# A change to a kernel

A Trainium2 kernel in raw Bass. Each change is traced through the code before it is run; then its result is given, and at the end why.

## The inputs

From the reference program:

~~~python
D_MODEL = 1024
BATCH = 1
SEQ = 256
DEPTH = 2
HEAD_DIM = 64
EPS = 1e-6
SWA_Q_HEADS = 8
SWA_KV_HEADS = 2
SWA_GROUP = SWA_Q_HEADS // SWA_KV_HEADS
WINDOW = 128
BLOCK = 128
SWA_WIDTH = SWA_Q_HEADS * HEAD_DIM
KV_WIDTH = SWA_KV_HEADS * HEAD_DIM
SSM_WIDTH = D_MODEL // 2
SSM_GROUP_CH = 16
SSM_GROUPS = SSM_WIDTH // SSM_GROUP_CH
SSM_STATE = 64
DT_MIN = 0.001
DT_MAX = 0.1
EVEN_IN = SWA_WIDTH + 2 * KV_WIDTH + SSM_WIDTH
EVEN_MIX = SWA_WIDTH + SSM_WIDTH
SB_HEADS = D_MODEL // HEAD_DIM
SB_WIDTH = SB_HEADS * HEAD_DIM
SB_BLOCK = 128
D_FF = -(-8 * D_MODEL // (3 * 256)) * 256
N_EVEN = (DEPTH + 1) // 2
N_ODD = DEPTH // 2
DEPTH_2 = 1
GLA_HEADS = 4
GLA_DK = 64
GLA_DV = 128
GLA_LOWRANK = 16
GLA_TAU = 16.0
GLA_CHUNK = 64
MOBA_HEADS = 8
MOBA_DH = 64
MOBA_BLOCK = 256
MOBA_TOPK = 3
MOBA_QCHUNK = 128
REL_BUCKETS = 32
REL_MAX_DIST = 128
MEM_LEN = 256
MEM_HEADS = 4
MEM_DH = 128
N_GROUPS = 4
EXPERTS_PER_GROUP = 8
N_EXPERTS = N_GROUPS * EXPERTS_PER_GROUP
def setup_inputs(seed=0):
    out = dict(first_inputs(seed))
    for name, value in second_inputs(seed + 1).items():
        if name != "x":
            out[name + "_2"] = value
    return out
def setup_inputs(seed=0):
    import zlib
    import numpy as np
    out = dict(_drawn_inputs(seed))
    spreads = {}
    factors = {'even_norm': 3.682,
     'q_norm': 5.761,
     'k_norm': 8.0,
     'sinks': 4.31,
     'ssm_a_re': 56.502,
     'ssm_c_im': 2.692,
     'ssm_b_glu': 8.0,
     'odd_norm': 2.729,
     'g_mem_2': 8.0,
     'g_mix_2': 3.109,
     'b_alpha_2': 3.601,
     'g_gla_head_2': 3.69,
     'g_cross_2': 8.0,
     'b_router_group_2': 28.896,
     'b_router_expert_2': 57.288,
     'g_final_2': 8.057,
     'g_moe_2': 8.0,
     'w_router_group_2': 2.77,
     'w_router_expert_2': 2.835}
    for name, (base, spread) in spreads.items():
        noise = np.random.default_rng([zlib.crc32(name.encode()), seed]).standard_normal(out[name].shape)
        drawn = base * np.exp(spread * noise) if base else spread * noise
        out[name] = __import__('jax').numpy.asarray(drawn.astype(out[name].dtype))
    for name, factor in factors.items():
        out[name] = (out[name] * factor).astype(out[name].dtype)
    return out
~~~

## The kernel

This version passes the check below. Parts that the changes do not touch are left out, as marked.

~~~python
from contextlib import ExitStack
import math
import numpy as np
import concourse.bass as bass
from concourse import mybir
F32 = mybir.dt.float32
F32R = mybir.dt.float32r
I32 = mybir.dt.int32
U32 = mybir.dt.uint32
ALU = mybir.AluOpType
ACT = mybir.ActivationFunctionType
AX = mybir.AxisListType
P = 128
T = 256
D = 1024
KT = D // P
# ... lines 17 to 31 left out
UNIT = 256
FFN_UNITS = D_FF // UNIT
SLOTS = 32
TEAM = P // SLOTS
TEAMS = N_EXPERTS // TEAM
TEAM_PIECES = TEAM * 6
# ... lines 38 to 57 left out
TILE_PLAN = ([("cols", ["v"]), ("norm0", VA * 2), ("u", ["a"] * 2), ("kv", ["a"]), ("q", ["a"] * 2),
# ... lines 59 to 76 left out
        TILE_COUNT[_name] = _i + 1
        TILE_WHO.append(_w)
ROW_NORM = {0: 0, 1: 8, 2: 16, 3: 24, 4: 32, 6: 40, 7: 48, 5: 56}
# ... lines 80 to 85 stand in the diff
    exact = REL_BUCKETS // 2
    nf = np.maximum(n, 1).astype(np.float32)
    large = exact + (np.log(nf / exact) / math.log(REL_MAX_DIST / exact) * (REL_BUCKETS - exact)).astype(np.int32)
# ... lines 89 to 92 left out
        self.engine, self.sem, self.count = engine, sem, 0
# ... lines 94 to 99 left out
def build(nc, a, out):
    with ExitStack() as ctx:
        def sb(name, shape, dt=F32):
            return ctx.enter_context(nc.sbuf_tensor(name, shape, dt))
# ... lines 104 to 107 left out
        def sem(name):
            return ctx.enter_context(nc.semaphore(name))
        ring_byte = next_byte()
        ring = sb("ring", [P, RING, PIECE])
        X = sb("X", [P, 2, D])
        XN = sb("XN", [P, 2, D])
        HT_byte = next_byte()
# ... lines 115 to 121 stand in the diff
        scan_chunks = sb("scan_chunks", [P, T])
        causal = sb("causal", [P, P], I32)
        one = sb("one", [P, 1])
        iota8 = sb("iota8", [P, 8])
        sinks = sb("sinks_b", [P, 16])
        router_b = sb("router_b", [P, 36])
        router_w = sb("router_w", [P, KT, 36])
# ... lines 129 to 134 stand in the diff
        ssm = sb("ssm", [P, 24, 16])
        ARENA = 16900
        arena_byte = next_byte()
        arena = sb("arena", [P, ARENA])
        def at(first, *shape):
            n = int(np.prod(shape))
            assert first + n <= ARENA
            v = arena[:, first:first + n]
            if len(shape) == 2:
                return v.rearrange("p (a b) -> p a b", a=shape[0])
            if len(shape) == 3:
                return v.rearrange("p (a b c) -> p a b c", a=shape[0], b=shape[1])
            return v
        rows = arena[0:ROWS, 12160:12288]
        Ec, Es = at(0, 16, T), at(4096, 16, T)
        scr = at(8192, 16, T)
        uT = at(12288, 4, T)
        qkv = at(13312, 2, 768)
        Bre, Bim, Cre, Cim = (at(14848 + 512 * i, 4, P) for i in range(4))
        braw = at(15872, 2, 256)
# ... lines 155 to 162 left out
        oq, ok, ov = at(0, 8, T), at(2048, 8, T), at(4096, 2, D)
        S1, A1, R1 = at(6144, 8, 384), at(9216, 8, 384), at(12288, 8, 384)
        g_q, g_k, g_v, g_r = at(0, 2, T), at(512, 2, T), at(1024, 2, 512), at(2048, 2, 512)
        m_q, m_k, m_v = at(3072, 4, T), at(4096, 4, T), at(5120, 2, 512)
        g_la, g_b, g_d1, g_d2 = at(6144, 2, T), at(6656, 2, T), at(7168, 2, T), at(7680, 2, T)
        g_x = [at(8192 + 512 * i, 2, T) for i in range(4)]
        g_kl, g_att, g_st, g_o = at(10240, 2, T), at(10752, 2, 4, P), at(11776, 2, 3, P), at(12544, 2, 4, P)
        g_gain = at(13568, 512)
        alrT = at(14080, T)
        S2, PT2 = at(6144, 8, 384), at(9216, 8, 384)
        g_osq = at(14336, 2, 4, P)
        sig = [at(c, 2, T) for c in (15360, 15872, 0, 512, 1024, 1536, 2048, 2560)]
        ptmp = at(10240, 2, 512)
        mem_raw = at(12288, 2, D)
        HTm = at(7168, KT, T)
        c_q, c_k, c_v, S3, PT3 = at(0, 4, T), at(1024, 4, T), at(2048, 2, 512), at(3072, 4, 512), at(5120, 4, 512)
        GE, GH, HB = at(8192, 2, 512), at(9216, 2, 512), at(10240, 2, 512)
        piece_hi = sb_over("piece_hi", [P, 4, PIECE], arena_byte, 0)
        piece_lo = [sb_over(f"piece_lo{i}", [P, PIECE], ring_byte, PIECE * i) for i in range(RING)]
        HT_hi, HT_lo = sb_over("HT_hi", [P, KT, T], arena_byte, 13312), sb_over("HT_lo", [P, KT, T], HT_byte, 0)
        HB_hi, HB_lo = (sb_over("HB_hi", [P, 2, 512], arena_byte, 15360),
# ... lines 184 to 190 stand in the diff
        rounds_i = need[:, 15:16].bitcast(I32)
        gfin = at(12288, D)
        rt = at(14848, 256)
        BT = XN[:, :, :].rearrange("p a (h k) -> p (a h) k", k=T)
        ps = ctx.enter_context(nc.psum_tensor("ps", [P, 8, 512], F32))
        bias_dram = nc.dram_tensor("bias_rows", (8, P, 384), F32, kind="Internal").ap()
        loaded = [sem(f"slot{i}_loaded") for i in range(RING)]
        piece_used = sem("piece_used")
        x_loaded, mem_loaded = sem("x_loaded"), sem("mem_loaded")
        rows_loaded, ssm_loaded, misc_loaded = sem("rows_loaded"), sem("ssm_loaded"), sem("misc_loaded")
        b_loaded = sem("b_loaded")
# ... lines 202 to 207 stand in the diff
        mean_sq, normed = sem("mean_square_ready"), sem("normed_ready")
        head_sq = sem("head_square_ready")
        mix_full, residual = sem("mix_full"), sem("residual_ready")
# ... lines 211 to 230 left out
        rt_arg, rt_exp, rt_w = sem("router_args"), sem("router_exp"), sem("route_w_ready")
        moe_consts, ranked = sem("moe_constants"), sem("ranks_and_rounds_ready")
        m_step, m_sel, m_round = sem("moe_vector_step"), sem("slots_chosen"), sem("ranks_lowered")
# ... lines 234 to 240 stand in the diff
        fin = sem("final_ready")
        v_order, a_order, g_order = sem("vector_order"), sem("scalar_order"), sem("gpsimd_order")
        def full_count(name, i):
# ... lines 244 to 247 left out
        def bank(name, i):
            return ps[:, TILE_NO[(name, i)] % 4, :]
        def open_tile(pe, name, i):
            n = TILE_NO[(name, i)]
            if n >= 4:
                pe.wait_ge(emptied[TILE_WHO[n - 4]], TILE_WHO[:n - 3].count(TILE_WHO[n - 4]))
# ... lines 254 to 257 left out
        def wait_emptied(eng, name, i):
            who, n = emptied_count(name, i)
            eng.wait_ge(emptied[who], n)
# ... lines 261 to 264 left out
        def over_teams(eng, first, team, lower=None):
# ... lines 266 to 273 left out
            rounds = eng.value_load(rounds_i[0:1, :], min_val=1, max_val=T // SLOTS)
# ... lines 275 to 282 left out
        def _(sp):
            def load(k, src, t=0, it=None):
                if k == RING - 4:
                    sp.wait_ge(bank_full, full_count("swa_o", 1))
                if k >= RING:
                    need = k - RING + 1
                    sp.wait_ge(piece_used, need if it is None else it * RING + need)
# ... lines 290 to 304 left out
            def ffn(name, layer):
                base = FIRST_PIECE[name]
                wg = a["ffn_w_gate"][layer].rearrange("(k p) n -> p k n", p=P)
                wu = a["ffn_w_up"][layer].rearrange("(k p) n -> p k n", p=P)
                wd = a["ffn_w_down"][layer].rearrange("(j k p) n -> j p k n", p=P, k=2)
                load(base, wg[:, :, 0:UNIT])
                load(base + 1, wu[:, :, 0:UNIT])
                for u in (1, 2):
                    load(base + 3 * u - 1, wg[:, :, u * UNIT:(u + 1) * UNIT])
                    load(base + 3 * u, wu[:, :, u * UNIT:(u + 1) * UNIT])
                    load(base + 3 * u + 1, wd[u - 1])
                with sp.Fori(0, (FFN_UNITS - 3) // 4) as it:
                    for i in range(4):
                        k = base + 3 * (3 + i) - 1
                        load(k, wg[:, :, bass.ds(it * (4 * UNIT) + (3 + i) * UNIT, UNIT)], it=it)
                        load(k + 1, wu[:, :, bass.ds(it * (4 * UNIT) + (3 + i) * UNIT, UNIT)], it=it)
                        load(k + 2, a["ffn_w_down"][layer][bass.ds(it * (4 * UNIT) + (2 + i) * UNIT, UNIT), :]
                             .rearrange("(k p) n -> p k n", p=P), it=it)
                load(base + 3 * FFN_UNITS - 1, wd[FFN_UNITS - 1])
            def moe():
                base = FIRST_PIECE["moe"]
                wg = a["w_exp_gate_2"][0].rearrange("e d f -> (e d) f")
                wu = a["w_exp_up_2"][0].rearrange("e d f -> (e d) f")
                wd = a["w_exp_down_2"][0].rearrange("e f n -> (e f) n")
                def team(g, it, look):
                    k = base
                    def put(src):
                        nonlocal k
                        sp.wait_ge(piece_used, g * TEAM_PIECES + (k - RING + 1))
# ... lines 334 to 348 stand in the diff
            group("u", w0, 768, 2)
            sp.wait_ge(rows_loaded, 16 * ROW_LOADS)
            sp.wait_ge(s_ops, 1)
# ... lines 352 to 370 left out
            for half in range(2):
                for i, name in enumerate(("odd_q", "odd_k", "odd_v")):
                    group(f"{name}{half}", a["odd_w_in"][0], D * i + 512 * half, 2)
# ... lines 374 to 387 left out
            for tb in range(2):
                sp.wait_ge(fin, tb + 1)
                sp.dma_start(out[0, tb * P:(tb + 1) * P, :], XN[:, tb, :]).then_inc(out_stored, 16)
            sp.wait_ge(out_stored, 32)
        @block.gpsimd
        def _(pool):
            o = Order(pool, g_order)
            o.mark(pool.memset(ident[:, :], 0.0))
# ... lines 396 to 406 left out
            pool.affine_select(out=ident[:, :], in_=ident[:, :], compare_op=ALU.not_equal, fill=1.0, base=0,
# ... lines 408 to 430 left out
            for j in range(STATE_TILES):
# ... lines 432 to 435 left out
                    pool.wait_ge(s_y, j - 1)
                for n, (x, y) in enumerate(((gre, Ec), (gim, Es), (gre, Es), (gim, Ec))):
# ... lines 438 to 443 stand in the diff
                .then_inc(bias_loaded, 16)
            pool.dma_start(g_gain, a["g_gla_head_2"][0].rearrange("h v -> (h v)").partition_broadcast(P))\
# ... lines 446 to 453 left out
            pool.iota(slot_no, [[0, TEAM], [1, SLOTS]], base=0, channel_multiplier=0,
# ... lines 455 to 457 left out
        def _(act):
            o = Order(act, a_order)
            row_loads = [(ROW_NORM[0], a["even_norm"][0]), (ROW_NORM[1], a["ffn_norm"][0]),
                         (ROW_NORM[2], a["odd_norm"][0]), (ROW_NORM[3], a["ffn_norm"][1]),
                         (ROW_NORM[4], a["g_mix_2"][0]), (ROW_NORM[6], a["g_cross_2"][0]),
                         (ROW_NORM[7], a["g_moe_2"][0]), (ROW_NORM[5], a["g_mem_2"]), (ROW_D, a["ssm_d"][0]),
# ... lines 464 to 478 left out
            def norm_sq(n, src):
                for tb in range(2):
# ... lines 481 to 486 left out
                    act.activation(XN[:, tb, :], src[:, tb, :], ACT.Square, scale=1.0 / 32,
                                   accum_out=ms[:, 2 * n + tb:2 * n + tb + 1]).then_inc(mean_sq, 1)
            def norm_columns(n, dst=HT):
                for i in (1, 3):
                    b = full_tile(act, f"norm{n}", i)
                    for kk in range(2):
                        kt = 2 * i + kk
                        ins = act.activation(dst[:, kt, :], b[:, kk * T:(kk + 1) * T], ACT.Copy,
                                             scale=cols[:, ROW_NORM[n] + kt:ROW_NORM[n] + kt + 1])
                    ins.then_inc(emptied["a"], 1)
            def empty(name, i, dst, rearr=None, scale=1.0, n=512):
# ... lines 498 to 500 left out
                act.activation(dst, b, ACT.Copy, scale=scale).then_inc(emptied["a"], 1)
            def softmax_exp(name, S, heads, spans, scale=1.0):
                act.wait_ge(scored, ATT[name] + 1)
                for k, (c0, c1) in enumerate(spans):
                    for h in range(heads):
                        i = k * heads + h
                        ins = act.activation(S[:, h, c0:c1], S[:, h, c0:c1], ACT.Exp, bias=sm[:, 16 + i:17 + i],
                                             scale=scale, accum_out=sm[:, 32 + i:33 + i])
# ... lines 509 to 512 left out
            def norm_columns_split(n):
                for i in (1, 3):
                    b = full_tile(act, f"norm{n}", i)
                    for kk in range(2):
                        kt = 2 * i + kk
                        ins = act.activation(HT_hi[:, kt, :], b[:, kk * T:(kk + 1) * T], ACT.Copy,
                                             scale=cols[:, ROW_NORM[n] + kt:ROW_NORM[n] + kt + 1])
                    ins.then_inc(ht_hi, 1)
            def piece_hi_part(layer, n, it=None):
# ... lines 522 to 524 left out
                if n >= 4:
                    act.wait_ge(piece_used, k - 3 if it is None else it * RING + (k - 3))
                act.activation(piece_hi[:, n % 4, :], ring[:, k % RING, :], ACT.Copy).then_inc(hi_made, 1)
            def glu(layer):
                base = layer * FFN_UNITS
                def unit(u, pieces, it=None):
                    act.wait_ge(gu_full, base + u + 1 if it is None else it * 4 + (base + u + 1))
                    act.activation(GE[:, u % 2, :], ps[:, 2 * (u % 2), :], ACT.Exp, scale=-1.0).then_inc(gate_exp, 1)
# ... lines 533 to 543 left out
            act.activation(ssm[:, 1, :], ssm[:, 0, :], ACT.Exp).then_inc(s_dt, 1)
            act.wait_ge(s_th, 1)
            act.activation(ssm[:, 4, :], ssm[:, 3, :], ACT.Exp).then_inc(s_decay, 1)
# ... lines 547 to 561 left out
            act.activation(scr[:, 4:8, :], scr[:, 0:4, :], ACT.Exp, scale=-1.0).then_inc(s_gele, 1)
            act.wait_ge(s_bneg, 1)
            for i in range(2):
# ... lines 565 to 568 left out
                ins.then_inc(emptied["a"], 1)
# ... lines 570 to 580 left out
            for half in range(2):
# ... lines 582 to 590 left out
                act.activation(S1, S1, ACT.Exp).then_inc(expd, 1)
# ... lines 592 to 617 left out
            act.activation(g_x[0], g_d1, ACT.Exp, scale=1.0 / GLA_TAU)
            act.activation(g_x[1], g_d1, ACT.Exp, scale=-1.0 / GLA_TAU)
            act.activation(g_x[2], g_d2, ACT.Exp, scale=1.0 / GLA_TAU)
            act.activation(ssm[:, 21, 0:8], g_b.rearrange("p a (n c) -> p (a n) c", c=GLA_CHUNK)[:, :, GLA_CHUNK - 1],
                           ACT.Exp, scale=1.0 / GLA_TAU)
            act.activation(g_x[3], g_b, ACT.Exp, scale=1.0 / GLA_TAU).then_inc(gla_e, 1)
            def gates(tiles):
                for i in tiles:
                    b = full_tile(act, "z", i)
                    act.activation(sig[i], b.rearrange("p (a b) -> p a b", a=2), ACT.Exp, scale=-1.0)\
                        .then_inc(emptied["a"], 1)
            gates((0, 1))
            for odd in range(2):
                b = full_tile(act, "g_o", odd).rearrange("p (b h v) -> p b h v", b=2, h=2)
                for tb in range(2):
                    ins = act.activation(g_o[:, tb, odd::2, :], b[:, tb], ACT.Copy)
                ins.then_inc(emptied["a"], 1)
            act.wait_ge(gla_e, 1)
            act.wait_ge(gla_in, 1)
            act.activation(at(14336, 2, 512), g_r, ACT.Exp, scale=-1.0).then_inc(r_exp, 1)
# ... lines 638 to 649 left out
            softmax_exp("c", S3, 4, ((0, T), (T, 2 * T)), scale=float(P) ** -0.5).then_inc(expd, 1)
# ... lines 651 to 655 left out
            for tb in range(2):
                act.wait_ge(rt_arg, tb + 1)
                q = rt[:, 128 * tb:128 * tb + 128]
                act.activation(q[:, 60:64], q[:, 0:4], ACT.Exp, bias=q[:, 64:65], accum_out=q[:, 65:66])
                act.activation(q[:, 66:67], q[:, 67:68], ACT.Exp).then_inc(rt_exp, 1)
            def gathered(g):
# ... lines 662 to 668 stand in the diff
                act.activation(mSWT, ps[:, 6, 0:T], ACT.Copy).then_inc(m_swt, 1)
            def first(g):
# ... lines 671 to 688 stand in the diff
        def _(pe):
            def piece(k, n, it=None):
                turn = 16 * (k // RING + 1)
                pe.wait_ge(loaded[k % RING], turn if it is None else it * 16 + turn)
                return ring[:, k % RING, :].rearrange("p (k c) -> p k c", k=n)
            def norm(n):
                banks = [open_tile(pe, f"norm{n}", i) for i in range(4)]
                for tb in range(2):
                    pe.wait_ge(normed, 2 * n + tb + 1)
                    for kt in range(KT):
                        c = (kt % 2) * T + tb * P
                        ins = pe.transpose(banks[kt // 2][:, c:c + P], XN[:, tb, kt * P:(kt + 1) * P], ident[:, :])
# ... lines 701 to 703 left out
            def feature_major(name, count, src=HT, kts=8, first=0):
                per = 2048 // kts // P
                for i in range(first, first + count):
                    w = piece(FIRST_PIECE[name] + i, kts)
                    for half in range(per // 2):
                        b = open_tile(pe, name, i * (per // 2) + half)
                        for f in range(2):
                            for kt in range(kts):
# ... lines 712 to 714 left out
                                if i > first and half == f == kt == 0:
                                    ins.then_inc(piece_used, 1)
                        ins.then_inc(bank_full, 1)
                pe.wait_ge(bank_full, full_count(name, (first + count) * (per // 2) - 1))
                pe.nop().then_inc(piece_used, 1)
            def token_major(name, count, src=HT):
                for i in range(count):
                    w = piece(FIRST_PIECE[name] + i, 8)
                    b = open_tile(pe, name, i)
                    for tb in range(2):
                        for kt in range(KT):
                            ins = pe.matmul(b[:, tb * 256:(tb + 1) * 256], src[:, kt, tb * P:(tb + 1) * P], w[:, kt, :],
                                            start=(kt == 0), stop=(kt == KT - 1))
                            if i and tb == kt == 0:
                                ins.then_inc(piece_used, 1)
                    ins.then_inc(bank_full, 1)
                pe.wait_ge(bank_full, full_count(name, count - 1))
                pe.nop().then_inc(piece_used, 1)
            def output_part(name, pieces, first, of):
                for n, i in enumerate(pieces, first):
# ... lines 735 to 744 left out
                    if n < of - 1:
                        ins.then_inc(piece_used, 1)
            def output_done(name):
                pe.wait_ge(mix_full, 2 * (RESIDUAL_NO[name] + 1))
                pe.nop().then_inc(piece_used, 1)
# ... lines 750 to 757 left out
            def glu(layer, peel=3):
# ... lines 759 to 765 left out
                def gate_up(buf, n, it=None, wait=None):
                    if wait is not None:
                        pe.wait_ge(gu_read, wait)
                    for j in range(2):
# ... lines 770 to 775 left out
                        ins.then_inc(gu_full if j else piece_used, 1)
                def down(buf, n, value, it=None, start=False, stop=False):
# ... lines 778 to 788 left out
                    if not stop:
                        ins.then_inc(piece_used, 3 if start else 2)
# ... lines 791 to 801 left out
                pe.nop().then_inc(piece_used, 1)
# ... lines 803 to 828 left out
            pe.transpose(open_tile(pe, "cols", 0)[:, 0:ROWS], rows[:, :], ident[0:ROWS, 0:ROWS]).then_inc(bank_full, 1)
# ... lines 830 to 1009 left out
            for i in range(4):
# ... lines 1011 to 1019 left out
                if i < 3:
                    ins.then_inc(piece_used, 1)
            pe.wait_ge(mix_full, 2 * (RESIDUAL_NO["mix_out"] + 1))
            pe.nop().then_inc(piece_used, 1)
# ... lines 1024 to 1037 left out
            for h in range(MEM_HEADS):
                b = open_tile(pe, "c_pt", h)
                for kb in range(2):
                    for tb in range(2):
                        ins = pe.transpose(b[:, kb * T + tb * P:kb * T + (tb + 1) * P],
                                           S3[:, h, tb * T + kb * P:tb * T + (kb + 1) * P], ident[:, :])
# ... lines 1044 to 1058 left out
            for tb in range(2):
                for kt in range(KT):
                    ins = pe.matmul(b[:, tb * 64:tb * 64 + 36], HT[:, kt, tb * P:(tb + 1) * P], router_w[:, kt, :],
                                    start=(kt == 0), stop=(kt == KT - 1))
# ... lines 1063 to 1069 left out
            pe.matmul(b[:, 64:96], ones, mAS[:, 0, :], start=True, stop=False)
            pe.matmul(b[:, 64:96], ones, mAS[:, 1, :], start=False, stop=True).then_inc(bank_full, 1)
            def gather(g, pay=lambda ins: None):
# ... lines 1073 to 1079 stand in the diff
            def turn(g):
                for tb in range(2):
                    ins = pe.transpose(ps[:, 6, tb * P:(tb + 1) * P], mSW[:, tb, :], ident[:, :])
# ... lines 1083 to 1086 left out
            def team(g, it, look):
                k = FIRST_PIECE["moe"]
                owed = False
                def take(n):
                    nonlocal k
                    pe.wait_ge(loaded[k % RING], g * (16 * TEAM_PIECES // RING) + 16 * (k // RING + 1))
                    w = ring[:, k % RING, :].rearrange("p (k c) -> p k c", k=n)
                    k += 1
                    return w
                def pay(ins):
                    nonlocal owed
# ... lines 1098 to 1119 stand in the diff
                            for e in range(TEAM):
                                own = slice(e * SLOTS, (e + 1) * SLOTS)
                                ins = pe.matmul(ps[own, 4 + c, :], mHT[:, 2 * half + f, own],
                                                w[e][:, f, c * 512:(c + 1) * 512], start=(half == f == 0),
                                                stop=(half == f == 1))
                                pay(ins)
                    ins.then_inc(m_y_full if half else piece_used, 1 if half else TEAM)
# ... lines 1127 to 1143 stand in the diff
                    gather(g + 1, pay)
                pe.wait_ge(m_swt, g + 1)
                pe.wait_ge(m_y["a"], g + 1)
                pe.wait_ge(m_y["v"], g + 1)
                for tb in range(2):
                    for half in range(2):
                        ins = pe.matmul(ps[:, 2 + 2 * tb + half, :], mSWT[:, tb * P:(tb + 1) * P],
                                        mY[:, half * 512:(half + 1) * 512], start=True, stop=True)
                        pay(ins)
# ... lines 1153 to 1158 left out
        def _(ve):
# ... lines 1160 to 1169 left out
            def norm(n, src):
# ... lines 1171 to 1173 left out
                for tb in range(2):
                    ve.tensor_scalar(XN[:, tb, :], src[:, tb, :], y[:, tb:tb + 1], None, ALU.mult).then_inc(normed, 1)
            def norm_columns(n, dst=HT):
                for i in (0, 2):
                    b = full_tile(ve, f"norm{n}", i)
                    for kk in range(2):
                        kt = 2 * i + kk
                        ins = ve.tensor_scalar(dst[:, kt, :], b[:, kk * T:(kk + 1) * T],
                                               cols[:, ROW_NORM[n] + kt:ROW_NORM[n] + kt + 1], None, ALU.mult)
                    ins.then_inc(emptied["v"], 1)
            def empty(name, i, dst, rearr=None, scale=None, n=512):
# ... lines 1185 to 1187 left out
                if scale is None:
                    ve.tensor_copy(dst, b).then_inc(emptied["v"], 1)
                else:
                    ve.tensor_scalar(dst, b, scale, None, ALU.mult).then_inc(emptied["v"], 1)
# ... lines 1192 to 1199 left out
            def masked_scores(name, S, mask, heads=range(8)):
                for h in heads:
# ... lines 1202 to 1205 left out
                    ins.then_inc(emptied["v"], 1)
                ve.wait_ge(emptied["v"], emptied_count(name + "_s", heads[-1])[1])
            def maxima(S, heads, spans, scale=1.0, sink=None):
# ... lines 1209 to 1218 left out
                ve.nop().then_inc(scored, 1)
# ... lines 1220 to 1232 left out
            def norm_columns_split(n):
                for i in range(4):
# ... lines 1235 to 1247 left out
                    ins.then_inc(emptied["v"], 1)
# ... lines 1249 to 1254 left out
            def glu(layer):
                base = layer * FFN_UNITS
                def unit(u, pieces, it=None):
# ... lines 1258 to 1264 left out
                    E, G, H = GE[:, buf, :], GH[:, buf, :], HB[:, buf, :]
                    gate, up = ps[:, 2 * buf, :], ps[:, 2 * buf + 1, :]
                    ve.wait_ge(gate_exp, nth(1, 1))
                    step(ve.tensor_scalar(E, E, 1.0, None, ALU.add), 1)
                    step(ve.reciprocal(G, E), 2)
                    step(ve.tensor_tensor(E, G, gate, ALU.mult), 3)
                    ve.tensor_tensor(H, E, up, ALU.mult).then_inc(gu_read, 1)
# ... lines 1272 to 1278 left out
                    for u in range(1, 5):
                        unit(u, (3 * u + 4, 3 * u + 5, 3 * u + 6), it)
                unit(FFN_UNITS - 2, (3 * FFN_UNITS - 2, 3 * FFN_UNITS - 1))
# ... lines 1282 to 1288 stand in the diff
            o.mark(ve.tensor_scalar(cols[:, ROW_QN:ROW_QN + 1], cols[:, ROW_QN:ROW_QN + 1], 0.125, None, ALU.mult))
            ve.tensor_scalar(ssm[:, 20, 0:4], cols[:, ROW_BGLU:ROW_BGLU + 4], -1.0, None, ALU.mult).then_inc(s_bneg, 1)
            norm(0, X)
# ... lines 1292 to 1315 left out
            o.mark(ve.reciprocal(K(13), K(12)))
# ... lines 1317 to 1360 left out
            ve.nop().then_inc(s_tab, 1)
# ... lines 1362 to 1365 left out
            ve.tensor_copy(Cre, b).then_inc(emptied["v"], 1)
# ... lines 1367 to 1406 left out
            for j in range(STATE_TILES):
# ... lines 1408 to 1415 left out
                ve.tensor_tensor(t3, bre, Es[:, j, :], ALU.mult).then_inc(emptied["v"], 1)
                ve.wait_ge(emptied["v"], emptied_count("bu", j)[1])
# ... lines 1418 to 1425 left out
                ve.nop().then_inc(s_g, 1)
# ... lines 1427 to 1433 left out
            ve.nop().then_inc(s_y_read, 1)
# ... lines 1435 to 1466 left out
            for half in range(2):
# ... lines 1468 to 1471 left out
                ve.nop().then_inc(scored, 1)
# ... lines 1473 to 1495 left out
            ve.tensor_copy(alrT[0:16, :], b[0:16, 0:T]).then_inc(emptied["v"], 1)
# ... lines 1497 to 1500 left out
            ins.then_inc(emptied["v"], 1)
            wait_emptied(ve, "g_a", 0)
            ve.nop().then_inc(gla_y, 1)
# ... lines 1504 to 1522 left out
            for odd in range(2):
# ... lines 1524 to 1527 left out
                ins.then_inc(emptied["v"], 1)
# ... lines 1529 to 1536 left out
            for hp in range(2):
                ve.scalar_tensor_tensor(g_st[:, hp, 2, :], g_st[:, hp, 1, :], ssm[:, 21, 4 * hp + 2:4 * hp + 3],
                                        b02[:, hp * 256 + P:hp * 256 + 2 * P], ALU.mult, ALU.add)\
                    .then_inc(emptied["v"], 1)
            wait_emptied(ve, "g_kv", 1)
            ve.nop().then_inc(gla_st, 1)
# ... lines 1543 to 1582 left out
            for i in range(4):
                b = full_tile(ve, "proj_g", i).rearrange("p (a b) -> p a b", a=2)
                ve.tensor_tensor(HT[:, 2 * i:2 * i + 2, :], b, sig[i], ALU.mult).then_inc(emptied["v"], 1)
                sigmoid(4 + i)
            wait_emptied(ve, "proj_g", 3)
            for i in range(4):
                b = full_tile(ve, "proj_m", i).rearrange("p (a b) -> p a b", a=2)
                t = ptmp[:, i % 2, :].rearrange("p (a b) -> p a b", a=2)
                ve.tensor_tensor(t, b, sig[4 + i], ALU.mult).then_inc(emptied["v"], 1)
# ... lines 1592 to 1627 left out
            ve.nop().then_inc(emptied["v"], 1)
# ... lines 1629 to 1650 left out
            both(lambda q: ve.reciprocal(q[:, 86:87], q[:, 65:66]),
                 lambda q: ve.tensor_scalar(q[:, 87:88], q[:, 66:67], 1.0, None, ALU.add))
            both(lambda q: ve.reciprocal(q[:, 87:88], q[:, 87:88]))
# ... lines 1654 to 1664 left out
            ve.tensor_reduce(need[:, 0:1], b[:, 64:96], AX.X, ALU.max).then_inc(emptied["v"], 1)
            wait_emptied(ve, "rank", 0)
            o.done(ve.tensor_scalar(need[:, 4:12], iota8[:, :], float(SLOTS), need[:, 0:1], ALU.mult, ALU.is_lt))
# ... lines 1668 to 1670 left out
            def lower(r):
                ve.tensor_scalar(mRK, mRK, -float(SLOTS), None, ALU.add).then_inc(m_round, 1)
                ve.wait_ge(m_round, r)
            def choose(g, it):
                for tb in range(2):
                    rk = mRK[:, tb, bass.ds(it * TEAM, TEAM)].unsqueeze(2).to_broadcast([P, TEAM, SLOTS])
                    ve.tensor_tensor(mS[:, tb, :].rearrange("p (e c) -> p e c", e=TEAM), rk, slot_no, ALU.is_equal)\
                        .then_inc(m_pick, 1)
                ve.wait_ge(m_pick, g * 2 + 2)
                for tb in range(2):
                    w = rw[:, tb, bass.ds(it * TEAM, TEAM)].unsqueeze(2).to_broadcast([P, TEAM, SLOTS])
                    ins = ve.tensor_tensor(mSW[:, tb, :].rearrange("p (e c) -> p e c", e=TEAM),
                                           mS[:, tb, :].rearrange("p (e c) -> p e c", e=TEAM), w, ALU.mult)
                ins.then_inc(m_sel, 1)
            def gathered(g):
# ... lines 1686 to 1692 stand in the diff
                gathered(g)
            def team(g, it, look):
# ... lines 1695 to 1711 stand in the diff
                    gathered(g + 1)
                for tb in range(2):
                    ve.wait_ge(m_out_full, g * 2 + (tb + 1))
                    ve.wait_ge(m_added[tb], g + 1)
                    for half in range(2):
                        xs = X[:, tb, half * 512:(half + 1) * 512]
                        ins = ve.tensor_tensor(xs, xs, ps[:, 2 + 2 * tb + half, :], ALU.add)
                    ins.then_inc(m_added[tb], 1)
                if not look:
                    ve.wait_ge(m_added[0], g + 2)
                    ve.wait_ge(m_added[1], g + 2)
                    ve.nop()
# ... lines 1724 to 1729 stand in the diff
            ve.wait_ge(gfin_loaded, 16)
            norm(8, X)
            for tb in range(2):
                ve.wait_ge(normed, 18)
                ve.tensor_tensor(XN[:, tb, :], XN[:, tb, :], gfin, ALU.mult).then_inc(fin, 1)
_INS = ["x", "even_norm", "even_w_in", "q_norm", "k_norm", "sinks", "ssm_a_re", "ssm_a_im", "ssm_b_re", "ssm_b_im",
# ... lines 1736 to 1738 left out
        "g_cross_2", "w_cq_2", "w_ckv_2", "w_co_2", "g_moe_2", "w_router_group_2", "b_router_group_2",
        "w_router_expert_2", "b_router_expert_2", "w_exp_gate_2", "w_exp_up_2", "w_exp_down_2", "g_final_2"]
def kernel(**inputs):
# ... lines 1742 to 1751 left out
    out = nc.dram_tensor("out_0_dram", (1, T, D), F32, kind="ExternalOutput").ap()
# ... lines 1753 to 1755 left out
~~~

## The check

Each version is built for the chip and then run in the instruction-level simulator with its race detector on. The run must end, and the outputs must be finite and agree with the reference within bounds. A version can fail by a data race, a semaphore race, a deadlock, NaN or inf, wrong values, a read of memory that it has not written, or a refusal by the build. The simulator fills memory that was never written with NaN and refuses most reads of bytes that still belong to an earlier tile.

## Change 1, to the kernel above

~~~diff
--- before.py
+++ after.py
@@ -80,6 +80,7 @@
 ROW_LOADS, MISC_LOADS = 17, 9
 RESIDUAL_NO = {"even_out": 0, "ffn0": 1, "odd_out": 2, "ffn1": 3, "mix_out": 4, "c_out": 5, "moe": 6}
 ROW_D, ROW_BGLU, ROW_BALPHA, ROW_QN, ROW_KN, ROW_ARE, ROW_AIM, ROWS = 64, 68, 72, 74, 75, 76, 92, 108
+ROW_MOE, COLS = ROWS, ROWS + KT
 RESIDUALS_BEFORE = {1: 1, 2: 2, 3: 3, 4: 4, 6: 5, 7: 6, 8: 7}
 def bucket_ranges():
     n = np.arange(T)
@@ -115,7 +116,7 @@
         HT = sb("HT", [P, KT, T])
         MT = sb("MT", [P, KT, T])
         ident = sb("ident", [P, P])
-        cols = sb("cols", [P, ROWS])
+        cols = sb("cols", [P, COLS])
         mask_swa = sb("mask_swa", [P, 384])
         mask_sb = sb("mask_sb", [P, 384])
         scan_heads = sb("scan_heads", [P, 384])
@@ -129,6 +130,7 @@
         alr_w = sb("alr_w", [P, KT, 16])
         alpha_w = sb("alpha_w", [16, T])
         relT = sb("relT", [8, REL_BUCKETS])
+        moe_gain = cols[:, ROW_MOE:ROW_MOE + KT]
         bias_row = sb("bias_row", [8, 384])
         ms = sb("ms", [P, 36])
         sm = sb("sm", [P, 160])
@@ -184,7 +186,7 @@
                         sb_over("HB_lo", [P, 2, 512], arena_byte, 10240))
         mGT, mS, mSW, mSWT = at(0, KT, P), at(1024, 2, P), at(1280, 2, P), at(1536, T)
         mHT, mY = at(1792, 4, P), at(2816, D)
-        mE, mG, mH = at(3840, 2, UNIT), at(5200, 2, UNIT), at(5712, 2, UNIT)
+        mE, mG, mH = at(3840, 2 * UNIT), at(5200, 2 * UNIT), at(5712, 2 * UNIT)
         mRK, mAS = at(4608, 2, N_EXPERTS), at(4672, 2, N_EXPERTS)
         earlier, ones, slot_no = at(4736, P), at(4864, P), at(4992, TEAM, SLOTS)
         need = at(5120, 16)
@@ -202,6 +204,7 @@
         gain_loaded = sem("gla_gain_loaded")
         bias_stored, bias_loaded = sem("bias_stored"), sem("bias_loaded")
         gfin_loaded, out_stored = sem("gfin_loaded"), sem("out_stored")
+        moe_gain_loaded = sem("moe_gain_loaded")
         ident_ready, consts_ready = sem("ident_ready"), sem("consts_ready")
         bank_full = sem("bank_full")
         emptied = {"v": sem("vector_emptied"), "a": sem("scalar_emptied")}
@@ -234,7 +237,8 @@
         m_pick = sem("plain_choosers_made")
         m_gathered, m_gt = sem("gathered_full"), {"v": sem("gathered_by_vector"), "a": sem("gathered_by_scalar")}
         m_turned, m_swt = sem("choosers_turned"), sem("choosers_ready")
-        m_gu, m_exp, m_hid = sem("experts_gate_up_full"), sem("experts_exp_ready"), sem("experts_hidden_ready")
+        m_gate, m_up = sem("experts_gate_full"), sem("experts_up_full")
+        m_exp, m_hid = sem("experts_exp_ready"), sem("experts_hidden_ready")
         m_h_turned, m_ht = sem("hidden_turned"), sem("hidden_turned_ready")
         m_y_full, m_y = sem("experts_out_full"), {"v": sem("out_by_vector"), "a": sem("out_by_scalar")}
         m_out_full, m_added = sem("scattered_full"), [sem("scattered_added_0"), sem("scattered_added_1")]
@@ -334,15 +338,15 @@
                         dst = ring[:, k % RING, :].rearrange("p (k c) -> p k c", k=src.shape[1])
                         sp.dma_start(dst, src).then_inc(loaded[k % RING], 16)
                         k += 1
-                    for half in range(2):
-                        for w in (wg, wu):
+                    for w in (wg, wu):
+                        for half in range(2):
                             for e in range(TEAM):
-                                put(w[bass.ds(it * (TEAM * D) + e * D, D), half * UNIT:(half + 1) * UNIT]
-                                    .rearrange("(k p) n -> p k n", p=P))
+                                put(w[bass.ds(it * (TEAM * D) + e * D, D), :]
+                                    .rearrange("(p k) n -> p k n", p=P)[:, KT // 2 * half:KT // 2 * (half + 1), :])
                     for half in range(2):
                         for e in range(TEAM):
                             put(wd[bass.ds(it * (TEAM * D_EXPERT) + e * D_EXPERT + half * UNIT, UNIT), :]
-                                .rearrange("(k p) n -> p k n", p=P))
+                                .rearrange("(p k) n -> p k n", p=P))
                 over_teams(sp, None, team)
             w0 = a["even_w_in"][0]
             sp.dma_start(X[:, :, :], a["x"][0].rearrange("(b p) d -> p b d", p=P)).then_inc(x_loaded, 16)
@@ -438,6 +442,7 @@
                     o.mark(pool.tensor_tensor(scr[:, 8 + 4 * b + n, :], x, y[:, j, :], ALU.mult))
                 pool.wait_ge(g_order, o.count)
                 pool.nop().then_inc(s_h, 1)
+            pool.dma_start(moe_gain, a["g_moe_2"][0].rearrange("(p k) -> p k", k=KT)).then_inc(moe_gain_loaded, 16)
             pool.wait_ge(bias_stored, 16)
             pool.wait_ge(bank_full, full_count("norm4", 3))
             pool.dma_start(BT, bass.AP(bias_dram.tensor, offset=P - 1, ap=[[383, P], [P * 384, 8], [1, T]]))\
@@ -662,7 +667,7 @@
                 act.wait_ge(m_gathered, g + 1)
                 for kt in range(4):
                     ins = act.activation(mGT[:, kt, :], ps[:, 0, kt * P:(kt + 1) * P], ACT.Copy,
-                                         scale=cols[:, ROW_NORM[7] + kt:ROW_NORM[7] + kt + 1])
+                                         scale=moe_gain[:, kt:kt + 1])
                 ins.then_inc(m_gt["a"], 1)
             def turned(g):
                 act.wait_ge(m_turned, g + 1)
@@ -671,18 +676,16 @@
                 gathered(g)
                 turned(g)
             def team(g, it, look):
-                for half in range(2):
-                    act.wait_ge(m_gu, g * 2 + (half + 1))
-                    act.activation(mE[:, half, :], ps[:, 2 + half, 0:UNIT], ACT.Exp, scale=-1.0).then_inc(m_exp, 1)
-                    act.wait_ge(m_h_turned, g * 2 + (half + 1))
-                    act.activation(mHT[:, 2 * half:2 * half + 2, :],
-                                   ps[:, 7 - half, 0:UNIT].rearrange("p (a b) -> p a b", a=2), ACT.Copy)\
-                        .then_inc(m_ht, 1)
+                act.wait_ge(m_gate, g + 1)
+                act.activation(mE, ps[:, 2, :], ACT.Exp, scale=-1.0).then_inc(m_exp, 1)
+                act.wait_ge(m_h_turned, g + 1)
+                act.activation(mHT, ps[:, 7, :].rearrange("p (a b) -> p a b", a=4), ACT.Copy).then_inc(m_ht, 1)
                 act.wait_ge(m_y_full, g + 1)
                 act.activation(mY[:, 0:512], ps[:, 4, :], ACT.Copy).then_inc(m_y["a"], 1)
                 if look:
                     gathered(g + 1)
                     turned(g + 1)
+            act.wait_ge(moe_gain_loaded, 16)
             over_teams(act, first, team)
             norm_sq(8, X)
         @block.tensor
@@ -1073,7 +1076,7 @@
                 pe.wait_ge(m_sel, g + 1)
                 for kt in range(KT):
                     for tb in range(2):
-                        ins = pe.matmul(ps[:, kt // 4, (kt % 4) * P:(kt % 4 + 1) * P], XN[:, tb, kt * P:(kt + 1) * P],
+                        ins = pe.matmul(ps[:, kt // 4, (kt % 4) * P:(kt % 4 + 1) * P], XN[:, tb, kt::KT],
                                         mS[:, tb, :], start=(tb == 0), stop=(tb == 1))
                         pay(ins)
                 ins.then_inc(m_gathered, 1)
@@ -1098,22 +1101,27 @@
                     if owed:
                         ins.then_inc(piece_used, TEAM)
                     owed = False
-                def gate_or_up(half, up):
-                    w = [take(KT) for e in range(TEAM)]
-                    for kt in range(KT):
-                        for e in range(TEAM):
-                            own = slice(e * SLOTS, (e + 1) * SLOTS)
-                            ins = pe.matmul(ps[own, 2 + half, up * UNIT:(up + 1) * UNIT], mGT[:, kt, own], w[e][:, kt, :],
-                                            start=(kt == 0), stop=(kt == KT - 1))
-                            pay(ins)
-                    ins.then_inc(m_gu if up else piece_used, 1 if up else TEAM)
-                def turn_hidden(half):
-                    pe.wait_ge(m_hid, g * 2 + (half + 1))
-                    for f in range(2):
-                        ins = pe.transpose(ps[:, 7 - half, f * P:(f + 1) * P], mH[:, half, f * P:(f + 1) * P], ident[:, :])
+                def gate_or_up(up):
+                    for half in range(2):
+                        w = [take(KT // 2) for e in range(TEAM)]
+                        for k4 in range(KT // 2):
+                            kt = KT // 2 * half + k4
+                            for e in range(TEAM):
+                                own = slice(e * SLOTS, (e + 1) * SLOTS)
+                                ins = pe.matmul(ps[own, 2 + up, :], mGT[:, kt, own], w[e][:, k4, :],
+                                                start=(kt == 0), stop=(kt == KT - 1))
+                                pay(ins)
+                        if half == 0:
+                            ins.then_inc(piece_used, TEAM)
+                    ins.then_inc(m_up if up else m_gate, 1)
+                def turn_hidden():
+                    pe.wait_ge(m_hid, g + 1)
+                    for half in range(2):
+                        for f in range(2):
+                            ins = pe.transpose(ps[:, 7, (2 * half + f) * P:(2 * half + f + 1) * P],
+                                               mH[:, half * UNIT + f:(half + 1) * UNIT:2], ident[:, :])
                     ins.then_inc(m_h_turned, 1)
                 def down(half):
-                    pe.wait_ge(m_ht, g * 2 + (half + 1))
                     w = [take(2) for e in range(TEAM)]
                     for f in range(2):
                         for c in range(2):
@@ -1127,17 +1135,15 @@
                 pe.wait_ge(m_gt["a"], g + 1)
                 pe.wait_ge(m_gt["v"], g + 1)
                 pe.wait_ge(m_added[0], g + 1)
-                gate_or_up(0, 0)
-                gate_or_up(0, 1)
+                gate_or_up(0)
                 owed = True
-                gate_or_up(1, 0)
-                turn_hidden(0)
-                gate_or_up(1, 1)
-                owed = True
+                gate_or_up(1)
+                pe.wait_ge(m_up, g + 1)
+                pe.nop().then_inc(piece_used, TEAM)
+                turn_hidden()
                 pe.wait_ge(m_added[1], g + 1)
+                pe.wait_ge(m_ht, g + 1)
                 down(0)
-                pe.wait_ge(m_swt, g + 1)
-                turn_hidden(1)
                 down(1)
                 owed = True
                 if look:
@@ -1282,7 +1288,7 @@
                 unit(FFN_UNITS - 1, ())
             ve.wait_ge(consts_ready, 1)
             b = full_tile(ve, "cols", 0)
-            ve.tensor_copy(cols[:, :], b[:, 0:ROWS]).then_inc(emptied["v"], 1)
+            ve.tensor_copy(cols[:, 0:ROWS], b[:, 0:ROWS]).then_inc(emptied["v"], 1)
             ve.wait_ge(emptied["v"], 1)
             are, aim = cols[:, ROW_ARE:ROW_ARE + 16], cols[:, ROW_AIM:ROW_AIM + 16]
             K = lambda i: ssm[:, i, :]
@@ -1686,7 +1692,7 @@
                 ve.wait_ge(m_gathered, g + 1)
                 for kt in range(4, KT):
                     ins = ve.tensor_scalar(mGT[:, kt, :], ps[:, 1, (kt - 4) * P:(kt - 3) * P],
-                                           cols[:, ROW_NORM[7] + kt:ROW_NORM[7] + kt + 1], None, ALU.mult)
+                                           moe_gain[:, kt:kt + 1], None, ALU.mult)
                 ins.then_inc(m_gt["v"], 1)
             def first(g):
                 choose(g, 0)
@@ -1695,17 +1701,16 @@
                 if look:
                     ve.wait_ge(m_turned, g + 1)
                     choose(g + 1, it + 1)
-                for half in range(2):
-                    gate, up = ps[:, 2 + half, 0:UNIT], ps[:, 2 + half, UNIT:2 * UNIT]
-                    E, G = mE[:, half, :], mG[:, half, :]
-                    ve.wait_ge(m_exp, g * 2 + (half + 1))
-                    ve.tensor_scalar(E, E, 1.0, None, ALU.add).then_inc(m_step, 1)
-                    ve.wait_ge(m_step, g * 6 + (3 * half + 1))
-                    ve.reciprocal(G, E).then_inc(m_step, 1)
-                    ve.wait_ge(m_step, g * 6 + (3 * half + 2))
-                    ve.tensor_tensor(E, G, gate, ALU.mult).then_inc(m_step, 1)
-                    ve.wait_ge(m_step, g * 6 + (3 * half + 3))
-                    ve.tensor_tensor(mH[:, half, :], E, up, ALU.mult).then_inc(m_hid, 1)
+                gate, up = ps[:, 2, :], ps[:, 3, :]
+                ve.wait_ge(m_exp, g + 1)
+                ve.tensor_scalar(mE, mE, 1.0, None, ALU.add).then_inc(m_step, 1)
+                ve.wait_ge(m_step, g * 3 + 1)
+                ve.reciprocal(mG, mE).then_inc(m_step, 1)
+                ve.wait_ge(m_step, g * 3 + 2)
+                ve.tensor_tensor(mE, mG, gate, ALU.mult).then_inc(m_step, 1)
+                ve.wait_ge(m_step, g * 3 + 3)
+                ve.wait_ge(m_up, g + 1)
+                ve.tensor_tensor(mH, mE, up, ALU.mult).then_inc(m_hid, 1)
                 ve.wait_ge(m_y_full, g + 1)
                 ve.tensor_copy(mY[:, 512:1024], ps[:, 5, :]).then_inc(m_y["v"], 1)
                 if look:
@@ -1724,6 +1729,7 @@
             ve.wait_ge(ranked, 1)
             for tb in range(2):
                 ve.nop().then_inc(m_added[tb], 1)
+            ve.wait_ge(moe_gain_loaded, 16)
             over_teams(ve, first, team, lower)
             ve.nop().then_inc(residual, 1)
             ve.nop().then_inc(residual, 1)
~~~

### Trace

1. The hunks, in order.
 - `COLS` = 108 + 8 = 116, and `cols` widens to 116 columns. `moe_gain` is columns 108 to 115.
 - `mE`, `mG` and `mH` become flat 512-wide views at the same offsets.
 - New semaphore `moe_gain_loaded`; `m_gu` splits into `m_gate` and `m_up`.
 - SP loads all gate, then all up, split by contraction rows instead of columns, with "(p k)" row order; down weights also go to "(p k)".
 - Pool gains one DMA into `moe_gain`.
 - ACT and VE scale `mGT` by `moe_gain`, and each handles one 512-wide pass per team. Both wait on the gain.
 - PE: gather takes `XN[:, tb, kt::KT]`. Gate goes to bank 2, up to bank 3, four transposes to bank 7, and an `m_swt` wait is dropped.
 - VE's `cols` copy narrows to 0:108.

2. Space. Visible bytes per partition are ring 12·2048·4 = 98304 (twelve slots, since the FFN loop moves 12 pieces per `it * RING`) and X, XN, HT, MT 32768. The arena is 67600, ident 512, cols 432, three 384-wide tensors 4608, scan_chunks 1024, and causal 512. Then one, iota8, sinks and router_b total 244, router_w 1152, alr_w 512, alpha_w 1024, relT 128, bias_row 1536, ms 144, sm 640 and ssm 1536. The sum is 212676. The Trainium skill gives about 208 KiB usable, 212992. With 32 more bytes the total is 212708. Rounding each odd tensor up to 32 bytes gives about 212800, still below. Left-out lines could hold another allocation; none is visible, and arena gap 5136 to 5200 is exactly the size of `rw`. Fits on the printed lines.

3. Are the new `cols` bytes written before being read? The VE copy covers 0:108 and the DMA covers 108:116, so they are disjoint. The source `a["g_moe_2"][0].rearrange("(p k) -> p k", k=KT)` is [128, 8]. The DMA sits after the `for j` loop and runs once, so 16 is the full count. ACT and VE both wait for 16 before `over_teams`, whose `first` holds the first reads. PE reads no gain. Closed.

4. Does the contraction index agree? Gather column m of `kt::KT` is feature 8m+kt, which lands on partition m of `mGT[:, kt, :]`. Gain `moe_gain[m, kt]` is g[8m+kt]. The weight row at partition p, index k, is 8p+k; half 0 holds k 0..3, half 1 holds 4..7, and `kt = KT // 2 * half + k4` matches. `kt::8` over 1024 gives 128 columns for kt = 0 and kt = 7 alike. A strided free dimension is an ordinary element step. The source shape [128, 4, 512] fills 2048 elements with k = 4, and `take(KT // 2)` views it the same way.

5. Hidden order. Column 256·half+f+2m goes to partition m of `mHT[:, 2*half+f]`. For f = 1, half = 1 the slice 257:512:2 has 128 entries. The down weight row at partition m, index f is 256·half+2m+f. The two agree.

6. Piece order and counts. SP puts gate half 0, gate half 1, up 0, up 1, down 0, down 1: 24 pieces, taken by PE in that order. `piece_used`:
 - gate half 0 end: 4
 - first up matmul pays the owed 4: 8
 - up half 0 end: 12
 - nop after `m_up`: 16
 - down(0): 20
 - owed, paid in gather or scatter: 24

 Can loading stall? With 12 slots, piece 12 needs 1, piece 15 needs 4, piece 16 needs 5, piece 20 needs 9 and piece 23 needs 12; each is reached before PE takes that piece. The paying matmul follows the gate's last one, and the skill says matmuls complete in program order. The nop would not itself prove completion, since the PSUM page warns that a nop only sees dispatch, but `pe.wait_ge(m_up, g + 1)` in front waits on the final up matmul's own increment. Ring reuse and the semaphore are ordered.

7. PSUM accumulation. Each expert writes its own 32-partition quadrant of bank 2 or 3, 512 fp32, one full bank. `start` holds only at kt = 0 and the chain runs to kt = 7 across both halves. The four quadrants clear separately. No second group shares the bank and quadrant, unlike the old gate and up. Legal.

8. Bank collisions. ACT reads bank 2 after `m_gate` while PE writes bank 3, a different bank. VE reads bank 2 after `m_exp`, and bank 3 after `m_up`. The scatter rewrites 2 and 3 only after PE waited `m_hid`, which follows both VE reads and, through `m_exp`, ACT's. The next team's gate waits `m_added[0]` at g+2, which is 1 initial plus g+1 adds. Banks 4 and 5 keep `m_added[1]` before down and the `m_y` waits before scatter.

9. The removed `m_swt` wait guarded the old half-1 transposes into bank 6, where ACT reads the choosers. All four transposes now use bank 7, so what remains is `mSWT` itself and the next turn. `pe.wait_ge(m_swt, g + 1)` still stands before the scatter that reads `mSWT`. The calls of `turn` for later teams are left out; the diff does not touch them.

10. Bank 7 and SBUF reuse. ACT copies bank 7 after `m_h_turned`; PE waits `m_ht` at g+1 before down, hence before any later transpose. `mHT` for g+1 is written after ACT waited `m_y_full` for g, whose matmul follows every read. `mH` is rewritten after VE waited the same. `mE` for g+1 follows that ACT wait too, which follows VE's last `mE` read through `m_hid`. `mGT` is rewritten after `m_gathered` g+2, later in PE order than the up matmuls.

11. VE counts. Three `m_step` increments per team: g = 0 waits 1, 2, 3; g = 1 waits 4, 5, 6; g = 7 waits 22, 23, 24. `m_hid`, `m_exp`, `m_ht`, `m_h_turned`, `m_gate` and `m_up` get one increment each per team and are awaited at g+1. Flat views give [P, 512] on both sides; ACT's `mHT` is [P, 4, 128] against bank 7 split by a = 4.

12. Is there a cycle? PE gate → ACT exp → VE steps, with PE finishing up independently → `m_hid` → transposes → ACT → `m_ht` → down → `m_y_full` → both copies. VE's early `choose(g+1)` waits `m_turned` for g, issued earlier. No link points back.

13. Forecast: no fault was found. The riskiest new access is SP overwriting the up half-1 slots after the bare nop, closed by `pe.wait_ge(m_up, g + 1)`. Remaining doubt lies in the tight space total and left-out lines.

Verdict before the run: it passes the check (chance of passing: 88 in 100).

### Result

The version passed the check. It also gave the right result on a Trainium2 chip.

## Why change 1 passed

A near version failed with a semaphore race:

~~~text
SemaphoreRace: PE (I-5805) increments semaphore 112:piece_used from 140 to 144 and is not ordered after SP (I-8477)'s wait for it >= 133, which can be met by PE (I-5769) (incremented it to 136) and also by this update: on hardware the wait may pass after either.
~~~

From that version to this one:

~~~diff
--- before.py
+++ after.py
@@ -1139,4 +1139,5 @@
                 owed = True
                 gate_or_up(1)
+                pe.wait_ge(m_up, g + 1)
                 pe.nop().then_inc(piece_used, TEAM)
                 turn_hidden()
~~~

The change ends the up pass with `pe.nop().then_inc(piece_used, TEAM)`, and that is where it could most easily have broken. The PSUM page states the rule: a nop's increment fires once earlier instructions are dispatched, not completed. Here `pe.wait_ge(m_up, g + 1)` precedes it. `m_up` is incremented by the last up matmul itself, and the tensor-engine page says matmuls complete in program order, so all earlier `piece_used` increments have landed.

The near version lacks only that wait. Its message fits a team starting at 128: gate half 0 makes 132, the first up matmul 136, up half 0 140 and the nop 144. SP's wait for 133 is the team's start plus 5, so it belongs to the team's seventeenth piece, the first down piece, which reuses the slot of gate half 1's first piece. It should be met by the increment to 136. An early nop could lift 132 to 136 instead, before gate half 1 was consumed. Which instruction each id is was inferred from the counts; the message does not name them.

The index permutations agree: gather, gain and gate/up weights use feature 8m+kt, and hidden columns and down rows use 256·half+2m+f.

The trace in hindsight. Step 6 decided it: it found that the nop shows dispatch only and that the `m_up` wait closes this. Step 13 names "the up half-1 slots"; the near message shows exposure already at the wait for 133, two groups of four pieces earlier, at gate half 1. Step 2's 212676 bytes recounts correctly, but the ring's 12 slots were inferred from the loop and the line that places `rw` is not printed, though its use over 2 × 32 columns gives 64. Step 9 rested on left-out calls of `turn`. The pass settles the space doubt and the left-out ordering under the check; the chip run gave the right result.

To carry over. When a count of freed buffers is raised by a TensorE nop, check that a wait on a semaphore incremented by the last reading matmul or a later one, or an explicit drain, stands before it, because the nop alone shows dispatch, and an early increment can also satisfy waits meant for earlier ones.
